# Reordered interleave of gate, pooling and head work, with the meta-value load moved to its point of use

A Trainium2 kernel in Tile, reviewed for correctness before it was run.

## The reference

~~~python
import jax, jax.numpy as jnp
from jax import lax
import numpy as np
D_MODEL = 1024
BATCH = 1
SEQ = 1024
DEPTH = 1
N_META = 16
HGRN_HEAD_V = 128
HGRN_WIDTH = D_MODEL // 2
HGRN_HEADS = HGRN_WIDTH // HGRN_HEAD_V
HGRN_EXPAND = 128
HGRN_KDIM = HGRN_HEADS * HGRN_EXPAND
CHUNK = 64
POOL_WINDOWS = (2, 4, 8, 16)
POOL_GROUPS = len(POOL_WINDOWS)
POOL_WIDTH = D_MODEL // 2
POOL_GROUP_DIM = POOL_WIDTH // POOL_GROUPS
D_FF = 2816
CONV_WIDTH = 3
EPS = 1e-6
LOG_FLOOR = 1e-30
SPLITS = (HGRN_KDIM, HGRN_KDIM, HGRN_WIDTH, HGRN_WIDTH, POOL_WIDTH, D_MODEL, D_MODEL)
IN_COLS = sum(SPLITS)
kernel_name = "hybrid_hgrn2_pool_convffn_trunk"
def rmsnorm(x, gain):
    xf = x.astype(jnp.float32)
    y = xf * lax.rsqrt(jnp.mean(xf * xf, axis=-1, keepdims=True) + EPS)
    return (y * gain.astype(jnp.float32)).astype(x.dtype)
def _hgrn2_chunk_step(state, xs):
    q, k, v, lf = xs
    c = q.shape[2]
    b = jnp.cumsum(lf, axis=2)
    o_inter = jnp.einsum('bhtk,bhkv->bhtv', q * jnp.exp(b), state)
    diff = b[:, :, :, None, :] - b[:, :, None, :, :]
    causal = (jnp.arange(c)[:, None] >= jnp.arange(c)[None, :])[None, None, :, :, None]
    decay = jnp.where(causal, jnp.exp(jnp.where(causal, diff, 0.0)), 0.0)
    scores = jnp.einsum('bhtk,bhtsk,bhsk->bhts', q, decay, k)
    o_intra = jnp.einsum('bhts,bhsv->bhtv', scores, v)
    b_last = b[:, :, -1, :]
    k_dec = k * jnp.exp(b_last[:, :, None, :] - b)
    new_state = jnp.exp(b_last)[..., None] * state + jnp.einsum('bhsk,bhsv->bhkv', k_dec, v)
    return new_state, o_inter + o_intra
def hgrn2(q, f_logit, i, g, lb, out_gain):
    bsz, L, _ = q.shape
    lb = lb.astype(jnp.float32)
    fl = f_logit.astype(jnp.float32)
    f = lb + (1.0 - lb) * jax.nn.sigmoid(fl)
    log_f = jnp.log(jnp.maximum(f, LOG_FLOOR))
    k = (1.0 - lb) * jax.nn.sigmoid(-fl)
    pad = CHUNK - N_META
    def prep(t, d):
        t = jnp.pad(t.astype(jnp.float32), ((0, 0), (pad, 0), (0, 0)))
        n = t.shape[1] // CHUNK
        return t.reshape(bsz, n, CHUNK, HGRN_HEADS, d).transpose(1, 0, 3, 2, 4)
    xs = (prep(q, HGRN_EXPAND), prep(k, HGRN_EXPAND), prep(i, HGRN_HEAD_V), prep(log_f, HGRN_EXPAND))
    state0 = jnp.zeros((bsz, HGRN_HEADS, HGRN_EXPAND, HGRN_HEAD_V), jnp.float32)
    _, o = lax.scan(_hgrn2_chunk_step, state0, xs)
    o = o.transpose(1, 0, 3, 2, 4).reshape(bsz, -1, HGRN_HEADS, HGRN_HEAD_V)[:, pad:]
    o = o * lax.rsqrt(jnp.mean(o * o, axis=-1, keepdims=True) + EPS)
    o = o.reshape(bsz, L, HGRN_WIDTH) * out_gain.astype(jnp.float32)
    return o * jax.nn.sigmoid(g.astype(jnp.float32))
def multiscale_pool(v, proj, scale):
    bsz, L, _ = v.shape
    vg = v.astype(jnp.float32).reshape(bsz, L, POOL_GROUPS, POOL_GROUP_DIM)
    cs0 = jnp.pad(jnp.cumsum(vg, axis=1), ((0, 0), (1, 0), (0, 0), (0, 0)))
    t1 = jnp.arange(1, L + 1)
    outs = []
    for gi, w in enumerate(POOL_WINDOWS):
        hi = cs0[:, 1:, gi]
        lo = jnp.pad(cs0[:, :L + 1 - w, gi], ((0, 0), (w - 1, 0), (0, 0)))
        cnt = jnp.minimum(t1, w).astype(jnp.float32)[None, :, None]
        outs.append((hi - lo) / cnt - vg[:, :, gi])
    pooled = jnp.stack(outs, axis=2)
    y = jnp.einsum('blgc,gcd->blgd', pooled, proj.astype(jnp.float32))
    return y.reshape(bsz, L, POOL_WIDTH) * scale.astype(jnp.float32)
def causal_dwconv(x, w, b):
    L = x.shape[1]
    xp = jnp.pad(x, ((0, 0), (CONV_WIDTH - 1, 0), (0, 0)))
    y = b
    for j in range(CONV_WIDTH):
        y = y + xp[:, j:j + L] * w[j]
    return y
def setup_inputs(seed: int = 0) -> dict:
    key = jax.random.key(seed)
    ks = jax.random.split(key, 24)
    nrm = lambda k, shape, s: jax.random.normal(k, shape, jnp.float32) * s
    gain = lambda k, shape: 1.0 + nrm(k, shape, 0.05)
    return {
        "x": nrm(ks[0], (BATCH, SEQ, D_MODEL), 1.0),
        "meta_tokens": nrm(ks[1], (N_META, D_MODEL), 1.0),
        "mix_norm_pre": gain(ks[2], (DEPTH, D_MODEL)),
        "mix_norm_post": gain(ks[3], (DEPTH, D_MODEL)),
        "w_in": nrm(ks[4], (DEPTH, D_MODEL, IN_COLS), D_MODEL ** -0.5),
        "hgrn_lower_bounds": nrm(ks[5], (DEPTH, HGRN_KDIM), 0.5),
        "hgrn_out_norm": gain(ks[6], (DEPTH, HGRN_WIDTH)),
        "w_branch_hgrn": nrm(ks[7], (DEPTH, HGRN_WIDTH, D_MODEL), HGRN_WIDTH ** -0.5),
        "pool_proj": nrm(ks[8], (DEPTH, POOL_GROUPS, POOL_GROUP_DIM, POOL_GROUP_DIM), POOL_GROUP_DIM ** -0.5),
        "pool_scale": gain(ks[9], (DEPTH, POOL_WIDTH)),
        "w_branch_pool": nrm(ks[10], (DEPTH, POOL_WIDTH, D_MODEL), POOL_WIDTH ** -0.5),
        "w_out": nrm(ks[11], (DEPTH, D_MODEL, D_MODEL), D_MODEL ** -0.5),
        "ffn_norm_pre": gain(ks[12], (DEPTH, D_MODEL)),
        "ffn_norm_post": gain(ks[13], (DEPTH, D_MODEL)),
        "ffn_w_gate": nrm(ks[14], (DEPTH, D_MODEL, D_FF), D_MODEL ** -0.5),
        "ffn_w_up": nrm(ks[15], (DEPTH, D_MODEL, D_FF), D_MODEL ** -0.5),
        "ffn_conv_w": nrm(ks[16], (DEPTH, CONV_WIDTH, D_FF), CONV_WIDTH ** -0.5),
        "ffn_conv_b": nrm(ks[17], (DEPTH, D_FF), 0.02),
        "ffn_w_down": nrm(ks[18], (DEPTH, D_FF, D_MODEL), D_FF ** -0.5),
    }
def reference(x, meta_tokens, mix_norm_pre, mix_norm_post, w_in, hgrn_lower_bounds, hgrn_out_norm,
              w_branch_hgrn, pool_proj, pool_scale, w_branch_pool, w_out, ffn_norm_pre, ffn_norm_post,
              ffn_w_gate, ffn_w_up, ffn_conv_w, ffn_conv_b, ffn_w_down):
    bsz = x.shape[0]
    meta = jnp.broadcast_to(meta_tokens[None].astype(x.dtype), (bsz, N_META, D_MODEL))
    h = jnp.concatenate([meta, x], axis=1)
    gam = jax.nn.softmax(hgrn_lower_bounds.astype(jnp.float32), axis=0)
    lbs = jnp.clip(jnp.cumsum(gam, axis=0) - gam[0], 0.0, 1.0)
    cuts = list(np.cumsum(SPLITS)[:-1])
    for l in range(DEPTH):
        u = rmsnorm(h, mix_norm_pre[l])
        proj = u @ w_in[l]
        q, f_logit, i_in, g_out, v_pool, gate_a, gate_b = jnp.split(proj, cuts, axis=-1)
        a = hgrn2(q, f_logit, i_in, g_out, lbs[l], hgrn_out_norm[l])
        p = multiscale_pool(v_pool, pool_proj[l], pool_scale[l])
        z = (jax.nn.sigmoid(gate_a.astype(jnp.float32)) * (a @ w_branch_hgrn[l])
             + jax.nn.sigmoid(gate_b.astype(jnp.float32)) * (p @ w_branch_pool[l]))
        h = h + rmsnorm(z @ w_out[l], mix_norm_post[l])
        u = rmsnorm(h, ffn_norm_pre[l])
        gt = causal_dwconv(u @ ffn_w_gate[l], ffn_conv_w[l], ffn_conv_b[l])
        y = (jax.nn.gelu(gt, approximate=True) * (u @ ffn_w_up[l])) @ ffn_w_down[l]
        h = h + rmsnorm(y, ffn_norm_post[l])
    return h[:, N_META:]
_drawn_inputs = setup_inputs
def setup_inputs(seed=0):
    import zlib
    import numpy as np
    out = dict(_drawn_inputs(seed))
    spreads = {}
    factors = {'ffn_conv_b': 4.908}
    for name, (base, spread) in spreads.items():
        noise = np.random.default_rng([zlib.crc32(name.encode()), seed]).standard_normal(out[name].shape)
        drawn = base * np.exp(spread * noise) if base else spread * noise
        out[name] = __import__('jax').numpy.asarray(drawn.astype(out[name].dtype))
    for name, factor in factors.items():
        out[name] = (out[name] * factor).astype(out[name].dtype)
    return out
~~~

## The kernel before

This version deadlocked:

~~~text
DeadlockException: Deadlock detected!
Tile vmeta_515_4232 (needed by I-4237, InstDMACopy from kernel.py::547) is waiting for a slot of tag 'vmeta' of pool 'sm' (bufs=2); all of that tag's slots are held by vmeta_446_3399, vmeta_451_3409.
Tile st_554_4494 (needed by I-4497, InstTensorCopy from kernel.py::641) is waiting for a slot of tag 'fm' of pool 'fm1' (bufs=26); all of that tag's slots are held by f_442_3395, f_447_3405, f_511_4228, f_523_4308, k_512_4229, k_524_4309, kb_525_4310, kt_542_4393, plh_490_3920, plh_497_4038, plh_519_4278, plh_533_4368, pll_491_3921, pll_498_4039, pll_520_4279, pll_534_4369, q_445_3398, q_450_3408, q_514_4231, q_526_4311, sc_463_3543, sc_467_3588, sc_550_4451, sg_531_4360, vh_535_4372, vh_541_4391.
Tile ds_561_4527 (needed by I-4528, InstMatmult from kernel.py::647) is waiting for a slot of tag 'ps' of pool 'ps432' (bufs=8); all of that tag's slots are held by ds_555_4495, ds_556_4498, ds_557_4507, ds_559_4515, ds_560_4518, pg_547_4410, pg_548_4411, pg_549_4412.
Tile whi_591_4740 (needed by I-4742, InstTensorCopy from kernel.py::123) is waiting for a slot of tag 'whi' of pool 'wst' (bufs=3); all of that tag's slots are held by whi_504_4170, whi_529_4356, whi_563_4572.
Tile wraw_627_5041 (needed by I-5042, InstDMACopy from kernel.py::795) is waiting for a slot of tag 'wraw' of pool 'wst' (bufs=3); all of that tag's slots are held by wraw_590_4738, wraw_598_4764, wraw_620_4952.
[cut]
~~~

Parts that the change does not touch are left out, as marked.

~~~python
from contextlib import ExitStack
import concourse.bass as bass
import concourse.tile as tile
from concourse import mybir
from concourse.masks import make_identity
from concourse._compat import with_exitstack
F32 = mybir.dt.float32
F32R = mybir.dt.float32r
U8 = mybir.dt.uint8
AF = mybir.ActivationFunctionType
ALU = mybir.AluOpType
P = 128
D = 1024
SEQ = 1024
NM = 16
L = SEQ + NM
KD = D // P
HALO = 2
T0 = NM - HALO
TQ = L - T0
CW = TQ // 3
TILES = ((0, 1), (2, 3, 4), (5, 6, 7))
KS = (range(8), range(7, -1, -1), range(8))
LAST = 2
LATE_ON_POOL = tuple(HALO + i * P for i in (4, 5, 6))
SEAM = (("W", "W", "W", "W", "W", "W", "0.take", "1.take 0.add W 0.square m.join 0.norm 1.add 1.square 1.norm"),
        ("", "0.feat | W 1.load", "W 1.feat m.joined m.take", "W m.add m.square", "W m.norm", "W", "m.feat 2.take 2.add", "2.square 3.take 2.norm 3.add", "W 3.square 4.take 3.norm 4.add 4.square 4.norm"),
        ("2.load", "W 2.feat", "W", "3.feat W quarters", "4.feat W 4.sums 4.t2 4.neg", "W 4.t1 4.b22",
         "5.take 4.d3 5.add 4.t3", "5.square 6.take 5.norm 6.add 4.t4", ""))
SEAM4 = ("6.square 5.feat 7.take 6.norm 7.add", "7.square 5.sums 7.norm", "6.feat 5.t2 5.neg 6.sums", "", "7.feat 6.t2 6.neg 7.sums", "7.t2 5.t1 6.t1", "", "7.neg 7.t1 5.b22", "6.b22 5.d3 6.d3 7.b22", "5.t3 7.d3 6.t3 7.t3 5.t4 6.t4 7.t4")
HEADS = 4
NCH = 8
FF = 2816
KF = FF // P
POOL_WINDOWS = (2, 4, 8, 16)
EPS = 1e-6
LOG_FLOOR = 1e-30
KT = 6
HT = 514
HN = HT - HALO
HP = 528
HO = 16 - HALO
EARLY = 4
EARLY_G = 2
SUMS_AT = {5: (2,), 6: (2, 1), 8: (3,), 9: (1, 3), 10: (1, 4), 11: (4, 0), 12: (0, 0)}
FM_SLOTS = 26
LP = 1088
U0 = LP - L
NRAW = 3
ZA = 4
AHEAD = 3
ORDER = ("h0 h1 PV0 PVa1 h0 h1 PVb1 h0 h1 PVa2 h0 h1 PVb2 sp0 h0 h1 PVa3 sp1 h0 h1 PVb3 h0 h1 h2 Ga2 sp2 h0 h1 h3 Gb2 sp3 "
         "h0 h1 Ga3 h2 h0 h1 Gb3 h3 h0 h1 h2 PP0 PP1 h3 h0 h1 h2 h3 PP2 PP3 h2 h3 w0 w1 BB0 w4 h2 h3 w4 BB1 sa0 sa1 h2 h3 BB2 h2 h3 "
         "BB3 w5 h2 h3 BB4 w4 w5 h2 h3 BB5 w5 h2 h3 BB6 h2 h3 BB7 w5 sa2 sa3 BA0 w2 BA1 w3 BA2 BA4 BA3 BA5 BA6 BA7")
POOLED = ()
TRUNC = False
CH_ALL = [(0, 348), (348, 346), (694, 346)]
CH_Q = [(0, CW), (CW, CW), (2 * CW, CW)]
@with_exitstack
def trunk_kernel(ctx: ExitStack, tc: tile.TileContext, x, meta_tokens, mix_norm_pre,
                 mix_norm_post, w_in, hgrn_lower_bounds, hgrn_out_norm, w_branch_hgrn,
                 pool_proj, pool_scale, w_branch_pool, w_out, ffn_norm_pre, ffn_norm_post,
                 ffn_w_gate, ffn_w_up, ffn_conv_w, ffn_conv_b, ffn_w_down, out):
    nc = tc.nc
    act, dve, pool_e, pe = nc.scalar, nc.vector, nc.gpsimd, nc.tensor
    cnt = [0]
    const = ctx.enter_context(tc.tile_pool(name="const", bufs=1))
    upool = ctx.enter_context(tc.tile_pool(name="upool", bufs=2))
    wst = ctx.enter_context(tc.tile_pool(name="wst", bufs=3))
    PSUM = bass.MemoryType.PSUM
    stage = {}
    def open_pool(key, bufs, space=bass.MemoryType.SB):
        stage[key] = ExitStack()
        cnt[0] += 1
        stage[key, "p"] = stage[key].enter_context(
            tc.tile_pool(name=f"{key}{cnt[0]}", bufs=bufs, space=space, reuse_waits="tile"))
    def close_pool(*keys):
        for key in keys:
            stage[key].close()
    dram = ctx.enter_context(tc.tile_pool(name="dram", bufs=1, space=bass.MemoryType.DRAM))
    def nm(s):
        cnt[0] += 1
        return f"{s}_{cnt[0]}"
    def slot(n, dtype=F32, name="s"):
        return stage["fm", "p"].tile([P, n], dtype, tag="fm", name=nm(name), padded_shape=[P, LP])
    def ubig(dtype, name, n=KD * LP):
        return upool.tile([P, n], dtype, tag="u", name=nm(name), padded_shape=[P, KD * LP])
    def bank(name="ps"):
        return stage["ps", "p"].tile([P, 512], F32, tag="ps", name=nm(name))
    def pair(name):
        return stage["pf", "p"].tile([P, 1024], F32, tag="pf", name=nm(name))
    def pair_banks(name="pt"):
        t = pair(name)
        return t[:, :512], t[:, 512:]
    def wraw_tile():
        return wst.tile([P, 1024], F32, tag="wraw", name=nm("wraw"), bufs=NRAW)
    def small(shape, name, tag, bufs=4):
        return sm.tile(shape, F32, tag=tag, name=nm(name), bufs=bufs)
    def rr(a):
        return a.bitcast(F32)
    open_pool("fm", FM_SLOTS)
    stage["sm"] = ExitStack()
    sm = stage["sm"].enter_context(tc.tile_pool(name="sm", bufs=4))
    open_pool("ps", 8, PSUM)
    eps_t = const.tile([P, 1], F32, name="eps_t")
    dve.memset(eps_t, EPS)
    act.activation(small([P, 1], "std", "ns"), eps_t, AF.Sqrt)
    ident = const.tile([P, P], F32, name="ident")
    make_identity(nc, ident)
    onesm = slot(P, name="onesm")
    pool_e.memset(onesm, 1.0 / P)
    onesr = const.tile([P, P], F32R, name="onesr")
    pool_e.tensor_copy(onesr, onesm)
    def gain_bc(src, name):
        t = slot(D, name=name)
        nc.sync.dma_start(t, src[0].partition_broadcast(P))
        return t
    def wsplit(src, n_k, n_c, eng=dve):
        raw = wst.tile([P, n_k * n_c], F32, tag="wraw", name=nm("wraw"), bufs=NRAW, padded_shape=[P, 1024])
        stage["load"] = nc.sync.dma_start(raw.rearrange("p (k c) -> p k c", k=n_k), src)
        hi = wst.tile([P, n_k * n_c], F32R, tag="whi", name=nm("whi"), padded_shape=[P, 1024])
        lo = wst.tile([P, n_k * n_c], F32R, tag="wlo", name=nm("wlo"), padded_shape=[P, 1024])
        act.copy(hi, raw)
        eng.tensor_tensor(lo, raw, rr(hi), ALU.subtract)
        return [(hi.rearrange("p (k c) -> p k c", k=n_k), lo.rearrange("p (k c) -> p k c", k=n_k))]
    def wsplit2(*srcs):
        raw, (hi, lo) = wraw_tile(), (wst.tile([P, 1024], F32R, tag=t, name=nm(t)) for t in ("whi", "wlo"))
        views = [[t[:, i * 512 : (i + 1) * 512].rearrange("p (k c) -> p k c", k=4) for t in (raw, hi, lo)] for i in range(2)]
        for (r, _, _), src in zip(views, srcs):
            stage["load"] = nc.sync.dma_start(r, src)
        act.copy(hi, raw)
        dve.tensor_tensor(lo, raw, rr(hi), ALU.subtract)
        return [(h, l) for _, h, l in views]
    class Loader:
        def __init__(self, srcs, get=wsplit):
            self.srcs, self.get, self.got, self.at = srcs, get, [], 0
            self.ahead()
        def ahead(self):
            while len(self.got) < min(len(self.srcs), self.at + AHEAD):
                self.got += self.get(*self.srcs[len(self.got)])
        def next(self):
            self.at += 1
            return self.got[self.at - 1]
    def wblock(w, k0, n_k, c0, n_c):
        return w[k0 * P : (k0 + n_k) * P, c0 : c0 + n_c].rearrange("(k p) c -> p k c", p=P)
    def mm3(ps, a, b, first, last):
        (ahi, alo), (bhi, blo) = a, b
        pe.matmul(ps, ahi, bhi, start=first, stop=False)
        pe.matmul(ps, ahi, blo, start=False, stop=False)
        pe.matmul(ps, alo, bhi, start=False, stop=last)
    def proj(*a, **k):
        for banks in proj_parts(*a, **k):
            pass
        return banks
    def proj_parts(w, col, n_k, xs, chunks, ws=None, name="pj", by_bank=0):
        if ws is None:
            ws, = wsplit(wblock(w, 0, n_k, col, P), n_k, P)
        whi, wlo = ws
        banks = [bank(name) for _ in chunks]
        for k in range(n_k - by_bank):
            if 0 < k == n_k // 2:
                yield banks
            for (lo, n), ps in zip(chunks, banks):
                xhi, xlo = xs(k, lo, n)
                pe.matmul(ps[:, :n], whi[:, k, :], xhi, start=(k == 0), stop=False)
                pe.matmul(ps[:, :n], whi[:, k, :], xlo, start=False, stop=False)
            for (lo, n), ps in zip(chunks, banks):
                xhi, _ = xs(k, lo, n)
                pe.matmul(ps[:, :n], wlo[:, k, :], xhi, start=False, stop=(k == n_k - 1))
        for (lo, n), ps in zip(chunks, banks):
            for k in range(n_k - by_bank, n_k):
                mm3(ps[:, :n], (whi[:, k, :], wlo[:, k, :]), xs(k, lo, n), False, k == n_k - 1)
        yield banks
    class Strassen:
        ORDER = ("P1", "P2", "P6", "P5", "P3", "P7", "P4")
        MOVING = dict(P1="b11", P2="b21", P3="b22", P4="t4", P5="t1", P6="t2", P7="t3")
        SECOND = ("P3", "P5", "P7")
        def __init__(self, units, run, early, quarters, base, halo, put, whole):
# ... lines 179 to 184 left out
            for u in run:
                self.seq += [(u, p) for p in self.ORDER if u >= early or p not in ("P1", "P2")]
            self.got, self.at, self.kept, self.begun = [], 0, [], {}
        def ahead(self, n):
            while len(self.got) < min(len(self.seq), self.at + n):
                i = len(self.got)
                if i % 2 == 0 and i // 2 < len(self.kept):
                    parts_, tags = self.kept[i // 2]
                    both = [wst.tile([P, 1024], F32R, tag=t, name=nm(t), bufs=NRAW) for t in tags]
# ... lines 194 to 198 left out
                if i % 2 == 0:
                    self.hi = wst.tile([P, 1024], F32R, tag="whi", name=nm("whi"))
                    self.lo = wst.tile([P, 1024], F32R, tag="wlo", name=nm("wlo"))
# ... lines 202 to 324 left out
    def row_rstd(ssq, rows, tag):
        std = small([P, 1], "std", tag + "s")
        act.activation(std[:rows], ssq[:rows], AF.Sqrt, bias=eps_t[:rows], scale=1.0 / D)
        rstd = small([P, 1], "rstd", tag + "r")
        dve.reciprocal(rstd[:rows], std[:rows])
        return rstd
    def norm_steps(row, rows, gbc):
        ssq = small([P, 1], "ssq", "nq")
        un = slot(D, name="un")
        act.activation(un[:rows], row[:rows], AF.Square, accum_out=ssq[:rows])
# ... lines 335 to 361 left out
    WIN = w_in[0]
    CQ, CF, CI, CG, CV, CA, CB = 0, 512, 1024, 1536, 2048, 2560, 3584
# ... lines 364 to 382 left out
    NPR = 4 * KF + 3 * HEADS
# ... lines 384 to 389 left out
    par = const.tile([P, NPR], F32, name="par")
# ... lines 391 to 393 left out
    lb = const.tile([P, HEADS], F32, name="lb")
    oml = const.tile([P, HEADS], F32, name="oml")
    def params():
# ... lines 397 to 399 left out
        gam = const.tile([P, HEADS], F32, name="gam")
        gsum = const.tile([P, HEADS], F32, name="gsum")
# ... lines 402 to 413 left out
    def split_wi(raw):
        if len(wi) < 3:
            hi, lo = (wst.tile([P, 1024], F32R, tag=t, name=nm(t)) for t in ("whi", "wlo"))
# ... lines 417 to 419 left out
        dve.tensor_tensor(lo, raw, rr(hi), ALU.subtract)
        wi.append((hi, lo))
    def v_mm(ps, t0, k):
        hi, lo = wi[k // 2]
        c = slice((k % 2) * 512, (k % 2) * 512 + 512)
        if t0 == 0:
            for n, b_ in ((2 * NM, hi), (NM, lo))[:: -1 if k else 1]:
                pe.matmul(ps[:n], um[:, k, :n], b_[:, c], start=(k == 0 and n > NM), stop=(k == KD - 1),
                          skip_group_check=True)
            return
        mm3(ps[:, :], (uhi[:, k, t0 : t0 + P], ulo[:, k, t0 : t0 + P]), (hi[:, c], lo[:, c]), k == 0, k == KD - 1)
    def v_out(ps, t0):
        if t0 == 0:
            act.copy(vm_hl[: 2 * NM], ps[: 2 * NM, :])
            nc.sync.dma_start(vm_low[:NM], vm_hl[NM : 2 * NM])
        else:
            v = slot(512, name="v")
            act.copy(v, ps)
            nc.sync.dma_start(vd[(t0 - NM) // P], v)
    uns = {}
    def v_norm(i):
        if i < len(vtiles):
            uns[i] = norm_rows(rows_in[i], vtiles[i][1], g1)
    t12 = {}
    def sums_of(t0):
        a = slice(t0 - 512, t0 - 512 + P)
        t1, t2 = t12[a.start] = halves_tmp(P)
        def more(j, src):
            if j == 0:
                dve.tensor_tensor(t1, src, rr(uhi[:, :4, a]), ALU.subtract)
                dve.tensor_tensor(t1, t1, rr(ulo[:, :4, a]), ALU.subtract)
            else:
                dve.tensor_tensor(t2, src, t1, ALU.subtract)
        return more
    def v_feat(i):
        if i < len(vtiles):
            t0, rows = vtiles[i]
            to_features(uns[i], rows, uhi, ulo, t0, sums_of(t0) if t0 >= NM + 5 * P else None)
            if t0 == 0:
                act.copy(um[:, :, :NM], rr(uhi[:, :, :NM]))
                dve.tensor_copy(um[:, :, NM:], rr(ulo[:, :, :NM]))
    vd = dram.tile([NCH, P, 512], F32, name="vscr")
    vmd = dram.tile([NM, 512], F32, name="vmscr")
    um = slot(2 * NM * KD, F32R, "um").rearrange("p (k c) -> p k c", k=KD)
    vm_ = slot(D, name="vm")
    vm_hl, vm_low = vm_[:, :512], vm_[:, 512:]
    LEVELS = (2, 4, 8, 16, 32, 64)
    SB = 32
    masks = {}
    mbase = const.tile([P, SB], U8, name="mbase")
    mtmps = slot(P + len(LEVELS) * P // 2, name="mtmps")
    mtmp = mtmps[:, :P]
    pool_e.memset(mtmp, 1.0)
    pool_e.affine_select(out=mtmp, in_=mtmp, compare_op=ALU.is_ge, fill=0.0, base=0,
                         pattern=[[-2, P // 2], [0, 2]], channel_multiplier=1)
    pool_e.affine_select(out=mtmp, in_=mtmp, compare_op=ALU.is_ge, fill=0.0, base=0,
                         pattern=[[2, P // 2], [1, 2]], channel_multiplier=-1)
    for w in (P // 2, SB):
        pool_e.tensor_tensor(mtmp[:, :w], mtmp[:, :w], mtmp[:, w : 2 * w], ALU.add)
    pool_e.tensor_copy(mbase, mtmp[:, :SB])
    for i, h in enumerate(l for l in LEVELS if l < SB):
        mt = mtmps[:, P + i * P // 2 : P + (i + 1) * P // 2]
        pool_e.memset(mt, 1.0)
        pool_e.affine_select(out=mt, in_=mt, compare_op=ALU.is_ge, fill=0.0, base=0,
                             pattern=[[-2 * h, P // (2 * h)], [0, h]], channel_multiplier=1)
        pool_e.affine_select(out=mt, in_=mt, compare_op=ALU.is_ge, fill=0.0, base=h - 1,
                             pattern=[[2 * h, P // (2 * h)], [0, h]], channel_multiplier=-1)
        for w in (SB, SB // 2):
            pool_e.tensor_tensor(mt[:, :w], mt[:, :w], mt[:, w : 2 * w], ALU.add)
        masks[h] = const.tile([P, SB // 2], U8, name=f"mask{h}")
        pool_e.tensor_copy(masks[h], mt[:, : SB // 2])
    HF = NM + HN
    M0 = 2 * NM
    def V(c, h):
        return heads[h]["v"][:, c * P : (c + 1) * P]
    def u_all(k, lo, n):
        return uhi[:, k, lo : lo + n], ulo[:, k, lo : lo + n]
    def u_q(k, lo, n):
        return uhi[:, k, T0 + lo : T0 + lo + n], ulo[:, k, T0 + lo : T0 + lo + n]
    def blocks(t, lo, h):
        return t[:, lo : NM + L].rearrange("p (b two h) -> p b two h", two=2, h=h)
    heads = [dict() for _ in range(HEADS)]
    def eng(op):
        return pool_e if op in POOLED else dve
    sgs = {}
    fdr, kdr = (dram.tile([HEADS, P, NM + L], F32, name=n) for n in ("fscr", "kscr"))
    kbdr = dram.tile([HEADS, P, SEQ], F32, name="kbscr")
    qdr = dram.tile([HEADS, P, TQ], F32, name="qscr")
    sgd = dram.tile([EARLY_G, P, TQ], F32, name="gscr")
    sgs = {}
    def post_g(h, pg):
        sg = slot(TQ, name="sg")
        for (lo, n), ps in zip(CH_Q, pg):
            act.activation(sg[:, lo : lo + n], ps[:, :n], AF.Sigmoid)
        if h < EARLY_G:
            nc.sync.dma_start(sgd[h], sg)
        else:
            sgs[h] = sg
    def put_f(m, half, g):
        n = HN if half else HF
        both = slot(2 * HP, name="fk")
        f, k = both[:, :n], both[:, HP : HP + n]
        act.activation(f, g, AF.Sigmoid)
        act.activation(k, g, AF.Sigmoid, scale=-1.0)
        dve.tensor_scalar(f, f, oml[:, m : m + 1], lb[:, m : m + 1], ALU.mult, ALU.add)
        dve.tensor_scalar(f, f, LOG_FLOOR, None, ALU.max)
        act.activation(k, k, AF.Copy, scale=oml[:, m : m + 1])
        t0 = NM + (HF if half else 0)
        for t, d in ((f, fdr), (k, kdr)):
            nc.sync.dma_start(d[m][:, t0 : t0 + n], t)
            if not half:
                nc.sync.dma_start(d[m][:, :NM], t[:, :NM])
        f2, k2 = (t[:, n - HN :].rearrange("p (b two) -> p b two", two=2) for t in (f, k))
        kb = g[:, n - HN :]
        b2 = kb.rearrange("p (b two) -> p b two", two=2)
        act.copy(b2[:, :, 0], k2[:, :, 0])
        dve.reciprocal(b2[:, :, 1], f2[:, :, 1])
        dve.tensor_tensor(b2[:, :, 1], b2[:, :, 1], k2[:, :, 1], ALU.mult)
        nc.sync.dma_start(kbdr[m][:, half * HN : half * HN + HN], kb)
    def head_steps(h):
        f, k, kb, q = slot(NM + L, name="f"), slot(NM + L, name="k"), slot(NM + L, name="kb"), slot(NM + L, name="q")
        vmeta = small([NM, P], "vmeta", "vmeta", 2)
        with tc.issue_after((stage["load"] if h >= 2 else gates.loaded).ins):
            nc.sync.dma_start(f, fdr[h])
            nc.sync.dma_start(q[:, NM + T0 :], qdr[h])
            nc.sync.dma_start(kb[:, M0:], kbdr[h])
            nc.sync.dma_start(k, kdr[h])
            nc.sync.dma_start(vmeta, vmd[:, h * P : (h + 1) * P])
        yield
        pool_e.memset(f[:, NM - 1 : NM], 1.0)
        pool_e.memset(k[:, NM - 1 : NM], 0.0)
        sc, near = slot(NCH * P, name="sc"), small([P, NCH * SB], "near", "near", 2)
        n3 = near.rearrange("p (c t) -> p c t", c=NCH)
        scm = small([NM, HALO], "scm", "scm", 2)
        pool_e.memset(near, 0.0)
        pool_e.memset(sc, 0.0)
        def grow(lv):
            lo = 0 if lv < NM else M0
            kc, fc, qc, fq_ = blocks(k, lo, lv), blocks(f, lo, lv), blocks(q, M0, lv), blocks(f, M0, lv)
            n, nq = (NM + L - lo) // (2 * lv), SEQ // (2 * lv)
            eng(f"uk{lv}.{h}").tensor_tensor(kc[:, :, 0, :], kc[:, :, 0, :], fc[:, :, 1, :1].to_broadcast([P, n, lv]),
                                             ALU.mult)
            if lv == 1:
                q2 = q[:, M0:].rearrange("p (b two) -> p b two", two=2)
                dve.tensor_tensor(q2, q2, fq_[:, :, 0, :].to_broadcast([P, nq, 2]), ALU.mult)
            else:
                eng(f"uq{lv}.{h}").tensor_tensor(qc[:, :, 1, :], qc[:, :, 1, :],
                                                 fq_[:, :, 0, :1].to_broadcast([P, nq, lv]), ALU.mult)
            dve.tensor_tensor(fc[:, :, 0, :1], fc[:, :, 0, :1], fc[:, :, 1, :1], ALU.mult)
        def level_mm(lv):
            ps = bank("sl")
            for c in range(NCH):
                t = M0 + c * P
                if lv >= SB:
                    for i in range(P // (2 * lv)):
                        s, n = t + 2 * lv * i, 2 * lv * i
                        pe.matmul(ps[n : n + lv, c * lv : (c + 1) * lv], k[:, s : s + lv], q[:, s + lv : s + 2 * lv],
                                  start=True, stop=True)
                    continue
                for n in range(0, P, SB):
                    own = slice(t + n, t + n + SB)
                    rhs = q[:, own].rearrange("p (b two h) -> p b two h", two=2, h=lv)[:, :, 1, :]
                    pe.matmul(ps[n : n + SB, c * SB // 2 : (c + 1) * SB // 2], k[:, own], rhs, start=True, stop=True)
            return ps
        def level_out(lv, ps):
            if lv >= SB:
                o3 = sc.rearrange("p (c t) -> p c t", c=NCH)
                p3 = ps[:, : NCH * lv].rearrange("p (c h) -> p c h", c=NCH)
                for i in range(P // (2 * lv)):
                    n = 2 * lv * i
                    act.copy(o3[n : n + lv, :, n + lv : n + 2 * lv], p3[n : n + lv])
                return
            o4 = near.rearrange("p (c b two h) -> p c b two h", c=NCH, two=2, h=lv)[:, :, :, 1, :]
            p4 = ps[:, : NCH * SB // 2].rearrange("p (c b h) -> p c b h", c=NCH, h=lv)
            nb = SB // (2 * lv)
            m4 = masks[lv].rearrange("p (o b h) -> p o b h", o=1, h=lv).to_broadcast([P, NCH, nb, lv])
            dve.copy_predicated(o4, m4, p4)
        q2, f2 = (t[:, M0:].rearrange("p (b two) -> p b two", two=2) for t in (q, f))
        dve.tensor_tensor(q2[:, :, 1], q2[:, :, 1], f2[:, :, 1], ALU.mult)
        ps = bank("sb")
        for c in range(NCH):
            for n in range(0, P, SB):
                own = slice(M0 + c * P + n, M0 + c * P + n + SB)
                pe.matmul(ps[n : n + SB, c * SB : (c + 1) * SB], kb[:, own], q[:, own], start=True, stop=True)
        grow(1)
        dve.copy_predicated(n3, mbase.rearrange("p (o t) -> p o t", o=1).to_broadcast([P, NCH, SB]),
                            ps[:, : NCH * SB].rearrange("p (c t) -> p c t", c=NCH))
        yield
        for lv in LEVELS:
            if lv == NM:
                pm = bank("sm")
                for i in range(HALO):
                    pe.matmul(pm[:NM, i : i + 1], k[:, i * NM : (i + 1) * NM], q[:, NM + T0 + i : NM + T0 + i + 1],
                              start=True, stop=True)
                act.copy(scm, pm[:NM, :HALO])
            ps = level_mm(lv)
            grow(lv)
            level_out(lv, ps)
            if lv == SB // 2:
                for n in range(0, P, SB):
                    act.copy(sc.rearrange("p (c t) -> p c t", c=NCH)[n : n + SB, :, n : n + SB], n3[n : n + SB])
            yield
        heads[h]["v"] = slot(NCH * P, name="vh")
        with tc.issue_after(stage["load"].ins):
            nc.sync.dma_start(heads[h]["v"].rearrange("p (c v) -> p c v", c=NCH),
                              vd[:, :, h * P : (h + 1) * P].rearrange("c p v -> p c v"))
        kt = slot(NCH * P, name="kt")
        for j in range(2):
            pt = bank("pt")
            for i in range(4):
                t = M0 + (4 * j + i) * P
                pe.transpose(pt[:, i * P : (i + 1) * P], k[:, t : t + P], ident)
            act.copy(kt[:, j * 512 : (j + 1) * 512], pt)
        pm = bank("pt")
        pe.transpose(pm[:NM, :P], k[:, NM:M0], ident)
        ktm = small([NM, P], "ktm", "ktm", 2)
        act.copy(ktm, pm[:NM, :P])
        yield
        st = slot(NCH * P, name="st")
        ps = bank("ds")
        pe.matmul(ps[:, :P], ktm, vmeta, start=True, stop=True)
        act.copy(st[:, :P], ps[:, :P])
        for j in range(2):
            ps = bank("ds")
            cs = [c for c in range(4 * j, 4 * j + 4) if c < NCH - 1]
            for c in cs:
                i = c - 4 * j
                pe.matmul(ps[:, i * P : (i + 1) * P], kt[:, c * P : (c + 1) * P], V(c, h), start=True, stop=True)
            for c in cs:
                i, t = c - 4 * j, M0 + c * P
                dve.scalar_tensor_tensor(st[:, (c + 1) * P : (c + 2) * P], st[:, c * P : (c + 1) * P],
                                         f[:, t : t + 1], ps[:, i * P : (i + 1) * P], ALU.mult, ALU.add)
        yield
        o, rs = slot(TQ, name="o"), slot(TQ, name="rs")
        if h < EARLY_G:
            sgs[h] = slot(TQ, name="sg")
            with tc.issue_after(stage["load"].ins):
                nc.sync.dma_start(sgs[h], sgd[h])
        pm = bank("po")
        pe.matmul(pm[:, :HALO], vmeta, scm, start=True, stop=True)
        act.copy(o[:, :HALO], pm[:, :HALO])
        for j in range(2):
            ps = bank("po")
            for i in range(4):
                c = 4 * j + i
                t = M0 + c * P
                pe.matmul(ps[:, i * P : (i + 1) * P], V(c, h), sc[:, c * P : (c + 1) * P], start=True, stop=False)
                pe.matmul(ps[:, i * P : (i + 1) * P], st[:, c * P : (c + 1) * P], q[:, t : t + P],
                          start=False, stop=True)
            act.copy(o[:, HALO + j * 512 : HALO + (j + 1) * 512], ps)
        act.activation(rs, o, AF.Square)
        rh, rl = split(rs, "r", eng(f"rsl.{h}"))
        yield
        for lo, n in CH_Q:
            ps = bank("ms")
            pe.matmul(ps[:, :n], onesr, rh[:, lo : lo + n], start=True, stop=False)
            pe.matmul(ps[:, :n], onesr, rl[:, lo : lo + n], start=False, stop=True)
            act.activation(rs[:, lo : lo + n], ps[:, :n], AF.Ln, bias=eps_t)
        act.activation(rs, rs, AF.Exp, scale=-0.5)
        dve.scalar_tensor_tensor(o, o, ong[:, h : h + 1], rs, ALU.mult, ALU.mult)
        eng(f"osg.{h}").tensor_tensor(o, o, sgs[h], ALU.mult)
        heads[h] = dict(o=o)
    pooled, pin = {}, {}
    phi, plo = [None] * HEADS, [None] * HEADS
    def post_pv(g, pv):
        w = POOL_WINDOWS[g]
        vp, s1 = slot(L, name="vp"), slot(L, name="s1")
        s2 = slot(L, name="s2") if w > 2 else None
        for (lo, n), ps in zip(CH_ALL, pv):
            act.copy(vp[:, lo : lo + n], ps[:, :n])
        cur, step = vp, 1
        bufs = [s1, s2]
        while step < w:
            nxt = bufs[0]
            bufs = bufs[::-1]
            a = 2 * step - 1
            dve.tensor_tensor(nxt[:, a:L], cur[:, a:L], cur[:, a - step : L - step], ALU.add)
            cur, step = nxt, 2 * step
        pooled[g] = (cur, vp)
    def pool_split(g):
        w = POOL_WINDOWS[g]
        cur, vp = pooled[g]
        if w > T0 + 1:
            c1 = small([P, 1], "c1", "c1", 2)
            dve.tensor_reduce(c1, vp[:, 0 : T0 + 1], mybir.AxisListType.X, ALU.add)
            dve.tensor_scalar(cur[:, T0 : T0 + 1], c1, float(w) / (T0 + 1), None, ALU.mult)
        dve.scalar_tensor_tensor(cur[:, T0:L], cur[:, T0:L], 1.0 / w, vp[:, T0:L], ALU.mult, ALU.subtract)
        pin[g] = split(cur[:, T0:L], "pl")
    def split(src, name, eng=dve):
        hi, lo_ = slot(TQ, F32R, name + "h"), slot(TQ, F32R, name + "l")
        act.copy(hi, src)
        eng.tensor_tensor(lo_, src, rr(hi), ALU.subtract)
        return hi, lo_
    def post_pp(g, pp):
        a, b_ = slot(TQ, F32R, "phi"), slot(TQ, F32R, "plo")
        for (lo, n), ps in zip(CH_Q, pp):
            act.activation(a[:, lo : lo + n], ps[:, :n], AF.Copy, scale=psc[:, g : g + 1])
            dve.scalar_tensor_tensor(b_[:, lo : lo + n], ps[:, :n], psc[:, g : g + 1], rr(a[:, lo : lo + n]),
                                     ALU.mult, ALU.subtract)
        phi[g], plo[g] = a, b_
    sas, sbs, z = {}, {}, {}
    sd = dram.tile([2 * KD, P, TQ], F32, name="sscr")
    GUNITS = [(k, j) for j in range(2) for k in "FQ"] + [(k, j) for k in "AB" for j in range(KD // 2)]
    def ghalo(u):
        return NM if GUNITS[u][0] == "F" else HALO
    def put_gate(u, i, h, a, b, c=None):
        kind, j = GUNITS[u]
        m, n = 2 * j + i, ghalo(u) + HN
        at = slice(n, n + HN) if h else slice(0, n)
        g = slot(at.stop - at.start, name="sg")
        dve.tensor_tensor(g, a, b, ALU.add)
        if c is not None:
            dve.tensor_tensor(g, g, c, ALU.add)
        if kind == "F":
            put_f(m, h, g)
            return
        if kind != "Q":
            act.activation(g, g, AF.Sigmoid)
        to = dict(Q=qdr, A=sd, B=sd)[kind]
        nc.sync.dma_start(to[m + (KD if kind == "B" else 0), :, at], g)
    def load_gate(d, b, m):
        d[m] = slot(TQ, name="sa")
        with tc.issue_after(stage["load"].ins):
            nc.sync.dma_start(d[m], sd[b * KD + m])
    def post_branch(d, m, qa):
        for (lo, n), ps in zip(CH_Q, qa):
# ... lines 746 to 765 left out
    BEGUN = [(e, p) for es in ((0, 1), (2, 3, UP0)) for p in ("P1", "P2") for e in es]
    KEPT = BEGUN + [(u, p) for u in (0, UP0) for p in Strassen.ORDER[2:]]
    kept = [[dram.tile([P, 1024], F32, name=f"kept{t}{h}") for h in "hl"] for t in range(len(KEPT) // 2)]
    def keep(*what, lo=None):
        tiles_ = [wst.tile([P, 1024], F32R, tag="whi", name=nm("whi"))]
        tiles_.append(wst.tile([P, 1024], F32R, tag="wlo", name=nm("wlo")) if lo is None else lo)
# ... lines 772 to 791 left out
    def keep_first(u):
        raw = wst.tile([P, 1024], F32R, tag="wraw", name=nm("wraw"), bufs=NRAW)
# ... lines 794 to 796 left out
    def keep_unit(u, w):
# ... lines 798 to 806 left out
        ADD, SUB = ALU.add, ALU.subtract
# ... lines 808 to 813 left out
    keeps = [keep_unit(0, ffn_w_gate[0]), keep_unit(UP0, ffn_w_up[0])]
    order = ORDER.split()
    order = [(o_[:-1], int(o_[-1])) for o_ in order]
    gq = {}
# ... lines 818 to 825 left out
    def halo_sums(bq, d):
# ... lines 827 to 829 left out
        n = d.stop - d.start
        t4 = small([P, 4 * n], "t4", f"t4{n}", 1).rearrange("p (k t) -> p k t", k=4)
        dve.tensor_tensor(t4, rr(bq["b21h"][0][:, :, d]), rr(bq["b11h"][0][:, :, d]), ALU.subtract)
        dve.tensor_tensor(t4, t4, rr(bq["b11l"][0][:, :, d]), ALU.subtract)
# ... lines 834 to 868 left out
    E = mybir.EngineType
    with tc.manual_schedule(engines={E.Activation, E.DVE, E.PE}):
# ... lines 871 to 929 left out
        for h in range(EARLY_G):
# ... lines 931 to 938 left out
            if h == 0:
                dve.tensor_tensor(vm_hl[:NM], vm_hl[:NM], vm_low[:NM], ALU.add)
                nc.sync.dma_start(vmd, vm_hl[:NM])
                gates.load_first(2)
                gates.ahead(4)
# ... lines 944 to 1021 left out
    hs = dram.tile([TQ, D], F32, name="hscr")
# ... lines 1023 to 1036 left out
    wlos = [dram.tile([P, D], F32, name=f"wlos{k}") for k in range(KD)]
    def wo_load(c, k):
        raw = wraw_tile()
        nc.sync.dma_start(raw, w_out[0][k * P : (k + 1) * P])
        hi, lo = (wst.tile([P, D], F32R, tag=t, name=nm(t)) for t in ("whi", "wlo"))
# ... lines 1042 to 1135 left out
    class Row:
# ... lines 1137 to 1145 left out
        def take(self):
            n = self.n
            self.m, self.ssq = slot(D, name="m1"), small([P, 1], "ssq2", "mq", 6)
            junk = t_tmp(D, "junk")
            dve.tensor_tensor(self.m[:n], self.x[:n], g2[:n], ALU.mult)
            act.activation(junk[:n], self.x[:n], AF.Square, accum_out=self.ssq[:n])
        def root(self, n, tag):
            self.std = small([P, 1], "std", tag + "s")
            act.activation(self.std[:n], self.ssq[:n], AF.Sqrt, bias=eps_t[:n], scale=1.0 / D)
        def scale(self, n, tag):
            rstd = small([P, 1], "rstd", tag + "r")
            dve.reciprocal(rstd[:n], self.std[:n])
            return rstd[:n]
# ... lines 1159 to 1163 left out
        def square(self):
            n, self.ssq, self.un = self.n, small([P, 1], "ssq", "nq"), slot(D, name="un")
            act.activation(self.un[:n], self.m[:n], AF.Square, accum_out=self.ssq[:n])
            self.root(n, "n")
# ... lines 1168 to 1174 left out
    WD = ffn_w_down[0]
    KH = KF // 2
    ysum = [dram.tile([P, 7, 512], F32, name=f"ysum{k}") for k in range(KH)]
    wsum = [dram.tile([P, 4, 512], F32, name=f"wsum{k}") for k in range(KH)]
# ... lines 1179 to 1203 left out
    UNITS = ([(j, 0) for j in range(EARLY)] + [(j, 1) for j in range(EARLY)]
             + [(j, up) for j in range(EARLY, KF // 2) for up in range(2)])
    RUN = [u for e in range(EARLY) for u in (e, e + EARLY)] + list(range(2 * EARLY, len(UNITS)))
# ... lines 1207 to 1254 left out
    def load_ops(s_, k):
# ... lines 1256 to 1259 left out
        if s_ == 3:
            t = loads[s_, k] = wst.tile([P, 1024], F32, tag="wlo", name=nm("yw"))
# ... lines 1262 to 1266 left out
        else:
            y, w = wst.tile([P, 1024], F32, tag="whi", name=nm("yt")), wraw_tile()
# ... lines 1269 to 1295 left out
    R = {}
# ... lines 1297 to 1375 left out
    ssq4 = const.tile([P, 2, NCH], F32, name="ssq4")
    NT = NCH // 2
# ... lines 1378 to 1412 left out
    def finish(t, left, right):
        std = small([P, 1], "std", "fstd")
        act.activation(std, ssq4[:, 0, t : t + 1], AF.Sqrt, bias=ssq4[:, 1, t : t + 1], scale=1.0 / D)
        rstd = small([P, 1], "rstd", "frstd")
        dve.reciprocal(rstd, std)
        row = hrow[t]
# ... lines 1419 to 1482 left out
_INS = ["x", "meta_tokens", "mix_norm_pre", "mix_norm_post", "w_in", "hgrn_lower_bounds", "hgrn_out_norm",
        "w_branch_hgrn", "pool_proj", "pool_scale", "w_branch_pool", "w_out", "ffn_norm_pre", "ffn_norm_post",
        "ffn_w_gate", "ffn_w_up", "ffn_conv_w", "ffn_conv_b", "ffn_w_down"]
_OUTS = [((1, SEQ, D), "float32")]
def kernel(**inputs):
# ... lines 1488 to 1494 left out
    for name in _INS:
        a = _np.ascontiguousarray(inputs[name])
        arrays[f"in_{name}_dram"] = a
        args.append(nc.dram_tensor(f"in_{name}_dram", a.shape, _mybir.dt.from_np(a.dtype), kind="ExternalInput").ap())
    for i, (shape, dtype) in enumerate(_OUTS):
        dt = _mybir.dt.from_np(_np.dtype(dtype))
        args.append(nc.dram_tensor(f"out_{i}_dram", shape, dt, kind="ExternalOutput").ap())
# ... lines 1502 to 1507 left out
~~~

## The change

The earlier interleave ran out of slots in the 26-slot `fm` pool while heads 0 and 1 were finishing and heads 2 and 3 were already loaded. The new `ORDER` does the remaining G projections first, spreads the pool projections over the level steps of heads 0 and 1, and starts heads 2 and 3 later and staggered. The small `vmeta` tile is now loaded in the step just before its first use, so its two buffers serve two heads at a time. The arithmetic is meant to stay the same.

~~~diff
--- before.py
+++ after.py
@@ -48,11 +48,11 @@
 U0 = LP - L
 NRAW = 3
 ZA = 4
 AHEAD = 3
-ORDER = ("h0 h1 PV0 PVa1 h0 h1 PVb1 h0 h1 PVa2 h0 h1 PVb2 sp0 h0 h1 PVa3 sp1 h0 h1 PVb3 h0 h1 h2 Ga2 sp2 h0 h1 h3 Gb2 sp3 "
-         "h0 h1 Ga3 h2 h0 h1 Gb3 h3 h0 h1 h2 PP0 PP1 h3 h0 h1 h2 h3 PP2 PP3 h2 h3 w0 w1 BB0 w4 h2 h3 w4 BB1 sa0 sa1 h2 h3 BB2 h2 h3 "
-         "BB3 w5 h2 h3 BB4 w4 w5 h2 h3 BB5 w5 h2 h3 BB6 h2 h3 BB7 w5 sa2 sa3 BA0 w2 BA1 w3 BA2 BA4 BA3 BA5 BA6 BA7")
+ORDER = ("h0 h1 G2 Ga3 h0 h1 Gb3 h0 h1 PVa0 h0 h1 PVb0 h0 h1 PVa1 h0 h1 PVb1 h0 h1 PVa2 sp0 h0 h1 PVb2 h0 h2 h1 "
+         "PVa3 sp1 h0 h1 h2 PVb3 h0 h1 h3 sp2 h2 sp3 h0 h1 PP0 PP1 h2 h3 PP2 PP3 w0 w1 BB0 w4 h2 h3 w4 BB1 sa0 sa1 h2 h3 BB2 h2 h3 "
+         "h3 BB3 w5 h2 h3 BB4 w4 w5 h2 h3 BB5 w5 h2 h3 BB6 h2 h3 h3 BB7 w5 h2 h3 sa2 sa3 BA0 w2 BA1 w3 BA2 BA4 BA3 BA5 BA6 BA7")
 POOLED = ()
 TRUNC = False
 CH_ALL = [(0, 348), (348, 346), (694, 346)]
 CH_Q = [(0, CW), (CW, CW), (2 * CW, CW)]
@@ -537,15 +537,13 @@
         dve.tensor_tensor(b2[:, :, 1], b2[:, :, 1], k2[:, :, 1], ALU.mult)
         nc.sync.dma_start(kbdr[m][:, half * HN : half * HN + HN], kb)
     def head_steps(h):
         f, k, kb, q = slot(NM + L, name="f"), slot(NM + L, name="k"), slot(NM + L, name="kb"), slot(NM + L, name="q")
-        vmeta = small([NM, P], "vmeta", "vmeta", 2)
         with tc.issue_after((stage["load"] if h >= 2 else gates.loaded).ins):
             nc.sync.dma_start(f, fdr[h])
             nc.sync.dma_start(q[:, NM + T0 :], qdr[h])
             nc.sync.dma_start(kb[:, M0:], kbdr[h])
             nc.sync.dma_start(k, kdr[h])
-            nc.sync.dma_start(vmeta, vmd[:, h * P : (h + 1) * P])
         yield
         pool_e.memset(f[:, NM - 1 : NM], 1.0)
         pool_e.memset(k[:, NM - 1 : NM], 0.0)
         sc, near = slot(NCH * P, name="sc"), small([P, NCH * SB], "near", "near", 2)
@@ -619,9 +617,11 @@
                 for n in range(0, P, SB):
                     act.copy(sc.rearrange("p (c t) -> p c t", c=NCH)[n : n + SB, :, n : n + SB], n3[n : n + SB])
             yield
         heads[h]["v"] = slot(NCH * P, name="vh")
+        vmeta = small([NM, P], "vmeta", "vmeta", 2)
         with tc.issue_after(stage["load"].ins):
+            nc.sync.dma_start(vmeta, vmd[:, h * P : (h + 1) * P])
             nc.sync.dma_start(heads[h]["v"].rearrange("p (c v) -> p c v", c=NCH),
                               vd[:, :, h * P : (h + 1) * P].rearrange("c p v -> p c v"))
         kt = slot(NCH * P, name="kt")
         for j in range(2):
~~~

## The check

The check is the build for the chip, then a run in the instruction-level simulator with its race detector on. The run must end, and the outputs must be finite and agree with the reference within bounds. The ways it can end:

A. it passes
B. a data race: two accesses to the same memory (SBUF, PSUM or DRAM) that nothing orders, a PSUM bank conflict among them
C. a semaphore race: a wait that different increments can meet, or an increment or clear that is not ordered with a wait and can change what the wait sees
D. deadlock or hang: instructions wait on each other for ever, whether the build finds the cycle, the simulator stops, or the run times out
E. NaN or inf turns up in an output or on the way
F. wrong values: finite, but they differ from the reference by more than the check allows
G. a read of memory that was never written or still holds another tile's data, or an access out of bounds
H. the build refuses the kernel: no space, an operand or instruction that the hardware rules do not allow, or a check of the builder such as low-precision accumulation
I. the chip stops the program with an error

## The review, before the run

The change is a schedule, so the main risk is slots. Slots of one tag are taken in code order. A stall therefore needs more live tiles than slots, after every engine has run as far ahead as it can.

**Step counts.** `head_steps` takes 12 resumptions: load, base, six `LEVELS`, transposes, `st`, `o`, final. In the new `ORDER`, h0, h1, h2 and h3 each occur 12 times. Each `spN` follows its `PVbN`, each `PPN` follows its `spN`, and G2/G3 come long before `sgs[h]` is read.

**`vmeta` (2 bufs).** It is allocated in step 9 and last read by `pe.matmul(pm[:, :HALO], vmeta, scm, ...)` in step 11. No step before 9 names it. Heads 0 and 1 finish step 11 before h2 reaches step 9, so at most two are live. The source `vmd` is a tracked DRAM tile written before the order starts. The Trainium skill's page "DMA: Bandwidth & Descriptors" says queue order alone would not protect this read; the tracked dependency does.

**Other small tags (2 bufs).** `near` lives over steps 2–6, `scm` over 6–11 and `ktm` over 9–10. h2 starts step 2 after h0 and h1 finish step 10, and its step 6 follows their step 12. All fit.

**`fm` (26), counted in code order.**
- After `PVb2`: heads 0/1 hold f, k, q, sc (8), `sg` holds 2, the group 0 split 2, and vp/cur of groups 1 and 2 hold 4. That is 16.
- h0 step 9, h2 load, h1 step 9: 17, 21, 22, with a peak of 23.
- `sp1`, then step 10 of both heads: at most 24, falling to 20. The old stall was here, with 26 slots held and `st_554` waiting.
- h2 step 2 leaves 20, and `PVb3` leaves 22.
- h0 and h1 step 11: peak 25, leaving 24.
- h3 load asks for four more: 28 in code order.

That last point is the doubtful one. The 24 include `rh` and `rl` of both heads. Their last reads are the `onesr` matmuls of step 12. PE needs no new `fm` slot to reach them.

The PSUM banks needed are one `sl` for h2 step 3 plus three `ms` per head, seven of 8. PE can therefore free four slots, leaving 20. The h3 load makes 24. `sp2` frees vp first (`dve.scalar_tensor_tensor(cur...)`) and then takes two: 25. The old report shows PE running ahead like this: `kt_536` was already released while `st_554` still waited. This point closes.

**BB phase.** phi/plo take 8. `sa0 sa1` look like the splits of the finished heads, 4 slots. Heads 2 and 3 peak at 12 together, because h3 now lags h2 around steps 9 and 10; in lockstep they would peak at 13. That is 24 plus the gate tiles in flight. It fits if the branch products do not stay in `fm`; the `post_branch` body is not shown. If all eight stayed there, the pool would overflow. This deserves the least trust.

**PSUM tag.** A half projection holds three banks across head steps. The steps between (`ds`, `sm`, `sb`, `sl`) add one or two in code order, under 8.

**Weight staging.** Six projections still precede PP, and the `w` tokens keep their order relative to PP and BB. The old report's tile numbering shows one weight load per finished projection, so the load-ahead count is unchanged. What stays hidden is whether the loader's sources follow `order` and whether a whole `G2` token is handled. `order` is parsed before the loop, and `PV0` already used the whole form. A fixed source list would pair weights wrongly and give wrong values.

**Races, reads, shapes, numerics.** The dependencies run through tracked tiles. The pads `f[:, NM - 1 : NM]` and `k[:, NM - 1 : NM]` are still set before use. `vmeta` keeps its shape [NM, P] and its slice. uhi/ulo are still read before BB. No operation, dtype or accumulation flag changes.

Chances: A 62%, B 1%, C 1%, D 25%, E 1%, F 4%, G 2%, H 3%, I 1%.

Forecast: A

## The result

The version deadlocked.

~~~text
DeadlockException: Deadlock detected!
Tile vh_680_5502 (needed by I-5505, InstDMACopy from kernel.py::624) is waiting for a slot of tag 'fm' of pool 'fm1' (bufs=26); all of that tag's slots are held by ah_644_5107, ah_646_5111, al_645_5108, al_647_5112, f_521_4345, f_571_4619, k_572_4620, phi_593_4725, phi_601_4752, phi_611_4854, phi_619_4881, plo_594_4726, plo_602_4753, plo_612_4855, plo_620_4882, q_524_4348, q_574_4622, sa_625_4903, sa_637_5052, sa_651_5197, sa_659_5345, sa_672_5441, sc_545_4460, sc_604_4799, sg_456_3492, sg_471_3667.
Tile whi_737_5823 (needed by I-5825, InstTensorCopy from kernel.py::779) is waiting for a slot of tag 'whi' of pool 'wst' (bufs=3); all of that tag's slots are held by whi_664_5387, whi_693_5578, whi_735_5814.
Tile wraw_762_5975 (needed by I-5976, InstDMACopy from kernel.py::795) is waiting for a slot of tag 'wraw' of pool 'wst' (bufs=3); all of that tag's slots are held by wraw_667_5398, wraw_753_5912, wraw_759_5960.
If the tiles on a line above must be live at the same time, raise bufs= for their tag or give some of them another tag.
  line 1502, in kernel: with _tile.TileContext(nc, schedule_with_timeline_sim=True) as tc:
~~~

## The repair

A later version passed the same check. Against the failing version:

~~~diff
--- before.py
+++ after.py
@@ -43,21 +43,21 @@
 EARLY = 4
 EARLY_G = 2
 SUMS_AT = {5: (2,), 6: (2, 1), 8: (3,), 9: (1, 3), 10: (1, 4), 11: (4, 0), 12: (0, 0)}
 FM_SLOTS = 26
 LP = 1088
 U0 = LP - L
 NRAW = 3
 ZA = 4
 AHEAD = 3
-ORDER = ("h0 h1 G2 Ga3 h0 h1 Gb3 h0 h1 PVa0 h0 h1 PVb0 h0 h1 PVa1 h0 h1 PVb1 h0 h1 PVa2 sp0 h0 h1 PVb2 h0 h2 h1 "
-         "PVa3 sp1 h0 h1 h2 PVb3 h0 h1 h3 sp2 h2 sp3 h0 h1 PP0 PP1 h2 h3 PP2 PP3 w0 w1 BB0 w4 h2 h3 w4 BB1 sa0 sa1 h2 h3 BB2 h2 h3 "
-         "h3 BB3 w5 h2 h3 BB4 w4 w5 h2 h3 BB5 w5 h2 h3 BB6 h2 h3 h3 BB7 w5 h2 h3 sa2 sa3 BA0 w2 BA1 w3 BA2 BA4 BA3 BA5 BA6 BA7")
+ORDER = ("h0 h1 PV0 PVa1 h0 h1 PVb1 h0 h1 h0 PVa2 h1 sp0 h0 h1 PVb2 h0 h1 sp1 h0 h1 h2 PVa3 h0 h1 sp2 h0 h3 "
+         "PVb3 h1 h0 h1 h0 h1 h2 Ga2 sp3 h0 h1 h2 h3 Gb2 h2 h3 sa0 PP0 PP1 h2 h3 Ga3 h2 h3 h2 Gb3 h3 h2 h3 PP2 PP3 h2 h3 sa1 h2 h3 w0 w1 "
+         "BB0 w4 h2 h3 w4 BB1 h2 h3 BB2 sa2 h3 BB3 w5 BB4 sa3 w4 w5 BB5 w5 BB6 BB7 w5 BA0 w2 BA1 w3 BA2 BA4 BA3 BA5 BA6 BA7")
 POOLED = ()
 TRUNC = False
 CH_ALL = [(0, 348), (348, 346), (694, 346)]
 CH_Q = [(0, CW), (CW, CW), (2 * CW, CW)]
 @with_exitstack
 def trunk_kernel(ctx: ExitStack, tc: tile.TileContext, x, meta_tokens, mix_norm_pre,
                  mix_norm_post, w_in, hgrn_lower_bounds, hgrn_out_norm, w_branch_hgrn,
                  pool_proj, pool_scale, w_branch_pool, w_out, ffn_norm_pre, ffn_norm_post,
                  ffn_w_gate, ffn_w_up, ffn_conv_w, ffn_conv_b, ffn_w_down, out):
~~~

## Why

**The fault.** The new `ORDER` runs all eight B-branch projections before heads 2 and 3 finish, five of them before head 2's step 9. Each of those five keeps a `fm` slot that nothing before the stall gives back.

**Which tile waits.** `f, k, kb, q` take consecutive names, so 521–524 and 571–574 are two heads. Heads 0 and 1 have already become `ah`/`al`, and h2 loads before h3. So 521–524 is head 2 and 571–574 is head 3. Head 2 still holds `sc_545`, last read in step 11, where its `vh` is read too. No other `vh` is held, so `vh_680` is head 2's, first written in step 9.

**Code order before it.** The ninth `h2` stands in `BB4 w4 w5 h2 h3 BB5`. Before it come `G2 Ga3 Gb3`, all four `PP`, `sa0 sa1` and BB0 to BB4. The names agree: `sa_625`, `sa_637`, then `ah_644` to `al_647`, then `sa_651`, `sa_659`, `sa_672`, then `vh_680`.

**The arithmetic of the 26:**
- `phi`/`plo`: 8, read by every BB up to BB7.
- `ah`/`al`: 4, the splits of heads 0 and 1, wanted by the BA projections.
- `sa`: 5, one per BB so far, from `d[m] = slot(TQ, name="sa")`.
- `sg_456`, `sg_471`: 2, the G outputs of heads 2 and 3, kept by `sgs[h] = sg` until step 12.
- Head 2: `f_521`, `q_524`, `sc_545`. Head 3: `f_571`, `k_572`, `q_574`, `sc_604`. Together 7.

In code order demand was already 27 at `sa_672`: 8+4+5+2, plus f, k, q, sc of both heads. The build got past that point because the transposes of head 2's step 9 released its `k`, and PE could reach them without a new `fm` slot. `vh_680` then found nothing free.

**Who waits for whom.** Every holder's last use lies after `vh_680` in code order:
- `f_521`, `q_524` and `sc_545` need steps 10 and 11, which read `vh` and `kt`; `kt` must follow `vh` in the tag.
- Head 3's tiles need its step 9 or later, which `ORDER` puts after head 2's step 10.
- `sg` needs step 12, and `phi`/`plo` need BB7.
- `ah`, `al` and `sa` need BA, which stands behind `sa2 sa3`, hence behind heads 2 and 3.

The waiter therefore waits for work that waits for it. That `sa` lives until BA is inferred from five being held, from the reference's sum of the two branch products, and from all BA following BB7; the body of `post_branch` is left out.

**The repair.** Only `ORDER` changes. Head 2's step 9 now stands after `PP2 PP3` and before BB0; head 3's stands just before `w0 w1 BB0`. At head 2's step 9 the same count gives 8 `phi`/`plo`, 2 `sg`, 3 for heads 0 and 1 (`sa1` comes later) and 8 for the two heads. That is 21, and 23 with `vh` and `kt`. Both heads finish before BB3, so the remaining `sa` tiles take slots they have released. At BB7 the count is 8+8+8 = 24.

This cures the fault: 26 slots suffice and the check passed. It is tight, because head 2's step 11 reaches 25 on this count.

Moving G2 and G3 later is not what frees this point, since their `sg` tiles are still held at head 2's step 9. The `vmeta` move is kept by the repair and has no part in the message.

**Not settled.** Whether moving the head steps alone, without the PV, G and `sp` moves, would pass was not run. The `whi` and `wraw` waiters are named after `vh_680` and their buffer counts are unchanged in the passing version, so they look like followers of the stall. The left-out loader lines do not allow proof.

## On a chip

The fault never reaches a chip: the tool message is a `DeadlockException` raised as the `TileContext` is left, so no program comes out of the build. This rests on that message and on the code; nothing shown describes a chip run.

## The review in hindsight

The review named the right place and the right letter's condition: "If all eight stayed there, the pool would overflow. This deserves the least trust." It then gave D 25% and forecast A.

The step that went wrong is "That is 24 plus the gate tiles in flight. It fits if the branch products do not stay in `fm`". The 24 was phi/plo 8, head splits 4 and heads 12. The 12 is right only with the two `sg` tiles of heads 2 and 3 in it, which the review had counted as "`sg` holds 2" earlier. The lines `sgs[h] = sg` and `tensor_tensor(o, o, sgs[h], ALU.mult)` in step 12 keep them alive through the whole BB phase. With them, its own peak was 24 before a single gate tile, and `load_gate` takes a `fm` slot for each one.

The body of `post_branch` was left out, so the life of `sa` could not be read directly. What was printed leaned against the hopeful reading: the reference adds the two branch products, and `ORDER` puts every BA after BB7. Counting up to the ninth `h2`, with each of the five BB before it keeping a slot, would have given 27 in code order before `vh`.

The early part of the count, on which most of the effort went, was not where this run stalled.

## What to carry to other kernels

When a change only reorders work over a shared slot pool, recount the live tiles at every phase of the new order, not only where the old version stalled. Carry long-lived tiles forward from phase to phase, above all results made early and consumed in a last step. For an operand that must wait for a partner, such as one half of a sum, assume its slot stays taken until the partner's place in the order unless a line shows otherwise. If every holder is released only by work that cannot run until the waiter has its slot, the build deadlocks even when only one slot is missing; work that is merely later in code order may still run ahead on another engine and free one.
